# A change to a kernel

A Trainium2 kernel in raw Bass for eight cores. Each change is traced through the code before it is run; then its result is given, and at the end why.

## The inputs

From the reference program:

~~~python
D_MODEL = 1024
BATCH = 1
SEQ = 512
DEPTH = 1
N_META = 16
CHUNK = 64
PAD = CHUNK - N_META
M_HEADS = 4
R_HEADS = 4
HEAD_DIM = D_MODEL // (M_HEADS + R_HEADS)
M_WIDTH = M_HEADS * HEAD_DIM
R_WIDTH = R_HEADS * HEAD_DIM
MIX_WIDTH = M_WIDTH + R_WIDTH
PROJ_WIDTH = 4 * M_WIDTH + 4 * R_WIDTH + 2 * M_HEADS
PEER_HEADS = 8
PEER_KEYS = 128
PEER_EXPERTS = PEER_KEYS * PEER_KEYS
PEER_TOPK = 16
PEER_QDIM = 256
PEER_TOKEN_BLOCK = 256
ROPE_BASE = 10000.0
EPS = 1e-6
kernel_name = "hymba_mlstm_retnet_peer_block"
F32 = jnp.float32
_drawn_inputs = setup_inputs
def setup_inputs(seed: int = 0) -> dict:
    key = jax.random.key(seed)
    ks = jax.random.split(key, 16)
    nrm = jax.random.normal
    x = nrm(ks[0], (BATCH, SEQ, D_MODEL), F32)
    meta_tokens = nrm(ks[1], (N_META, D_MODEL), F32)
    norm1_w = 1.0 + 0.01 * nrm(ks[2], (DEPTH, D_MODEL), F32)
    w_in = nrm(ks[3], (DEPTH, D_MODEL, PROJ_WIDTH), F32) * D_MODEL ** -0.5
    i_bias = 0.1 * nrm(ks[4], (DEPTH, M_HEADS), F32)
    f_bias = jnp.linspace(3.0, 6.0, M_HEADS, dtype=F32)[None, :] + 0.01 * nrm(ks[5], (DEPTH, M_HEADS), F32)
    gate_bias = jnp.concatenate([i_bias, f_bias], axis=-1)
    m_norm_w = 1.0 + 0.01 * nrm(ks[6], (DEPTH, M_WIDTH), F32)
    r_norm_w = 1.0 + 0.01 * nrm(ks[7], (DEPTH, R_WIDTH), F32)
    w_out = nrm(ks[8], (DEPTH, MIX_WIDTH, D_MODEL), F32) * MIX_WIDTH ** -0.5
    norm2_w = 1.0 + 0.01 * nrm(ks[9], (DEPTH, D_MODEL), F32)
    peer_w_query = nrm(ks[10], (DEPTH, D_MODEL, PEER_HEADS * PEER_QDIM), F32) * D_MODEL ** -0.5
    peer_sub_keys = nrm(ks[11], (DEPTH, 2, PEER_KEYS, PEER_QDIM // 2), F32) * (PEER_QDIM // 2) ** -0.5
    peer_w_down = nrm(ks[12], (DEPTH, PEER_EXPERTS, D_MODEL), F32) * D_MODEL ** -0.5
    peer_w_up = nrm(ks[13], (DEPTH, PEER_EXPERTS, D_MODEL), F32) * PEER_HEADS ** -0.5
    final_norm_w = 1.0 + 0.01 * nrm(ks[14], (D_MODEL,), F32)
    return {"x": x, "meta_tokens": meta_tokens, "norm1_w": norm1_w, "w_in": w_in,
            "gate_bias": gate_bias, "m_norm_w": m_norm_w, "r_norm_w": r_norm_w, "w_out": w_out,
            "norm2_w": norm2_w, "peer_w_query": peer_w_query, "peer_sub_keys": peer_sub_keys,
            "peer_w_down": peer_w_down, "peer_w_up": peer_w_up, "final_norm_w": final_norm_w}
def setup_inputs(seed=0):
    import zlib
    import numpy as np
    out = dict(_drawn_inputs(seed))
    spreads = {}
    factors = {'m_norm_w': 23.843, 'r_norm_w': 41.726, 'norm2_w': 21.29, 'final_norm_w': 33.123}
    for name, (base, spread) in spreads.items():
        noise = np.random.default_rng([zlib.crc32(name.encode()), seed]).standard_normal(out[name].shape)
        drawn = base * np.exp(spread * noise) if base else spread * noise
        out[name] = __import__('jax').numpy.asarray(drawn.astype(out[name].dtype))
    for name, factor in factors.items():
        out[name] = (out[name] * factor).astype(out[name].dtype)
    return out
~~~

## The kernel

This version passes the check below. Parts that the changes do not touch are left out, as marked.

~~~python
import math
from contextlib import ExitStack
import concourse.bass as bass
from concourse import mybir
F32 = mybir.dt.float32
F32R = mybir.dt.float32r
F16 = mybir.dt.float16
BF16 = mybir.dt.bfloat16
U32 = mybir.dt.uint32
ALU = mybir.AluOpType
ACT = mybir.ActivationFunctionType
AX = mybir.AxisListType
CORES = 8
P = 128
D = 1024
KD = D // P
SEQ = 512
META = 16
PAD = 16
TOK = PAD + META + SEQ
NQ = SEQ // CORES
MH, RH = 4, 4
NH = MH + RH
HQ = MH * NQ
PH = 8
PAIRS = PH // 2
TOPK = 16
# ... lines 28 to 30 left out
SCALE = P ** -0.5
SMALL = 32
ROWS = [SMALL, P, P, P, P]
KT = len(ROWS)
T0 = [sum(ROWS[:t]) for t in range(KT)]
assert T0[-1] + ROWS[-1] == TOK
OWN = slice(TOK - NQ, TOK)
OWN0 = TOK - NQ - T0[-1]
# ... lines 39 to 46 stand in the diff
G_ROWS = 2 * F_ROW
G_FIRST = TOK // 2
RING = 8
B_Q = 0
B_KM = B_Q + KD + 1
B_KR_LAST = B_KM + MH
B_KR = [B_KM - 1] + list(range(B_KR_LAST, B_KR_LAST + RH - 1))
B_O = B_KR_LAST + RH - 1
B_V = B_O + KD
B_WO = B_V + NH
B_PQ = B_WO + NH
B_END = B_PQ + 4 * PAIRS
# ... lines 59 to 72 stand in the diff
def blocks_used(b):
    return b + 1 if b < B_KM else b if b < B_KR_LAST else b + 1 - RH
def ring_use(b):
    if b < B_V:
# ... lines 77 to 81 left out
def mixer_peer_kernel(nc, x_keys, x_own_in, w_blocks, w_gates, gate_bias, head_gain_in, gain1_in, gain2_in, final_gain,
                      keys_in, consts_in, gate_consts, rope_in, ret_in, w_experts, out):
    ctx = ExitStack()
    with ctx:
        def sb(name, shape, dt=F32, scope=ctx):
            return scope.enter_context(nc.sbuf_tensor(name, shape, dt))
        def sem(name):
            return ctx.enter_context(nc.semaphore(name))
        def share_place(name, *groups):
            made, most = [], 0
            for group in groups:
                with ExitStack() as region:
                    made += [sb(n, shape, dt, region) for n, shape, dt in group]
                most = max(most, sum(math.prod(shape[1:]) * (2 if dt in (F16, BF16) else 4) for n, shape, dt in group))
            sb(name, [P, -(-most // 4)])
            return made
        raw = sb("raw", [P, RING, D])
        ident = sb("ident", [P, P])
        one_row = sb("one_row", [1, P])
        consts = sb("consts", [P, C_END])
# ... lines 102 to 105 left out
        xt_h, xt_l, wv = share_place("xt_place", [("xt_h", [P, KD, TOK], F32R), ("xt_l", [P, KD, TOK], F32R)],
# ... lines 107 to 110 left out
        with ExitStack() as mixer_rows:
            xn_h = sb("xn_h", [P, KT, D], F32R, mixer_rows)
            xn_l = sb("xn_l", [P, KT, D], F32R, mixer_rows)
            with ExitStack() as region:
                xf = sb("xf", [P, KT, D], scope=region)
                gain_row = sb("gain_row", [1, D], scope=region)
                junk = sb("junk", [P, D], scope=region)
                wg = sb("wg", [P, KD, G_ROWS], scope=region)
                wg_split = sb("wg_split", [P, KD, 2, G_ROWS], F32R, region)
            with ExitStack() as region:
                krot = sb("krot", [P, 2, TOK], scope=region)
# ... lines 122 to 128 stand in the diff
                pm_l = sb("pm_l", [P, KT, HQ], F32R, region)
        with ExitStack() as region:
            rows = sb("rows", [P, GRING, 2, D], scope=region)
        pq_early = []
# ... lines 133 to 137 left out
        qp_h, qp_l, paT, gmask, diag, junk2, query_rows, qx, sc = share_place(
# ... lines 139 to 149 left out
        eidx = sb("eidx", [P, PAIRS, TOPK], U32)
        dist = sb("dist", [P, PAIRS, TOPK])
        expd = sb("expd", [P, PAIRS, TOPK])
        den = sb("den", [P, PAIRS, 2])
# ... lines 154 to 174 stand in the diff
        hstat = sb("hstat", [P, 2, 4, 2])
        rden = sb("rden", [P, 2])
        ps = ctx.enter_context(nc.psum_tensor("ps", [P, 8, 512], F32))
        x_loaded = [sem(f"x_loaded{t}") for t in range(KT)]
        w_loaded = [sem(f"w_loaded{u}") for u in range(RING)]
        gathered = [sem(f"gathered{s}") for s in range(GRING)]
        first_loaded, wg_loaded, const_loaded, rope_loaded, table_loaded = (
            sem(n) for n in ("first_loaded", "wg_loaded", "const_loaded", "rope_loaded", "table_loaded"))
        res_loaded, stored = sem("res_loaded"), sem("stored")
        ident_ready, gain_spread = sem("ident_ready"), sem("gain_spread")
        pq_loaded = [sem(f"pq_loaded{i}") for i in range(PAIRS)]
        q_rows_ready, q_tr = sem("q_rows_ready"), sem("q_tr")
        wv_loaded = [sem(f"wv_loaded{g}") for g in range(2)]
# ... lines 188 to 199 stand in the diff
        y_done = sem("y_done")
        query_read, q_turned, doubled, hg_doubled = (sem(n) for n in ("query_read", "q_turned", "doubled", "hg_doubled"))
        best_routed, qx_ready, sc_done, sc_ready, sc_used = (sem(n) for n in ("best_routed", "qx_ready", "sc_done", "sc_ready", "sc_used"))
        dist_ready, exp_ready, routed, dotted, gated, diag_ready, added = (
            sem(n) for n in ("dist_ready", "exp_ready", "routed", "dotted", "gated", "diag_ready", "added"))
        h_squared, h_summed, y_squared, y_summed, f_r, f_dve = (
            sem(n) for n in ("h_squared", "h_summed", "y_squared", "y_summed", "f_r", "f_dve"))
        block = ctx.enter_context(nc.Block())
        def per_head(ap):
            return ap.rearrange("p (h q) -> p h q", q=NQ)
# ... lines 210 to 215 left out
        def tile_cols(t):
            return slice(T0[t], T0[t] + ROWS[t])
# ... lines 218 to 223 left out
        def pair(j):
            return slice(j * P, (j + 1) * P)
        def token_half(n):
            return xt2[:, 2 * n:2 * n + 2, :, :].rearrange("p j a q -> p (j a q)"), ps[:, 1 + 2 * n, 0:2 * P]
        def turned_query(i, half):
            at = (2 + i % 2) * P
            return ps[:, 2 + half, at:at + P]
# ... lines 231 to 236 stand in the diff
        def _(sp):
            def load_block(b):
                n = ring_use(b)
                if n >= RING:
                    before = RINGED[n - RING]
                    if before in B_KR:
                        sp.wait_ge(k_lo, B_KR.index(before) + 1)
# ... lines 244 to 264 left out
            sp.dma_start(consts[:, :], consts_in).then_inc(const_loaded, 16)
            sp.dma_start(gconst[:, :], gate_consts).then_inc(const_loaded, 16)
            for b in range(B_KM, B_KR_LAST):
                load_block(b)
# ... lines 269 to 275 stand in the diff
            for b in range(B_O + 1, B_V):
                load_block(b)
            sp.wait_ge(k_done, RH)
            for h in range(NH):
                sp.dma_start(wv[:, h, :], w_blocks[B_V + h, :, :]).then_inc(wv_loaded[h // MH], 16)
            sp.dma_start(h_res[:, :], x_own_in).then_inc(res_loaded, 16)
            sp.dma_start(gain2[:, :], gain2_in).then_inc(res_loaded, 16)
            sp.dma_start(fgain[:, :], final_gain).then_inc(res_loaded, 16)
            for b in range(B_WO, B_PQ):
                load_block(b)
# ... lines 286 to 293 stand in the diff
            sp.wait_ge(pa_done, 2 * (KD // 2))
            load_queries(1)
            sp.wait_ge(w_used, blocks_used(B_WO - 1))
            load_queries(3)
            sp.wait_ge(f_dve, 1)
            sp.dma_start(out[:, 0:512], hg[0:NQ, 0:512]).then_inc(stored, 16)
            sp.wait_ge(stored, 32)
        @block.gpsimd
        def _(pool):
            def split_low(h):
                pool.wait_ge(k_hi, h + 1)
                nc.gpsimd.tensor_tensor(wk_l[:, h % 2, :], raw[:, ring_use(B_KR[h]) % RING, :], wk_h[:, h % 2, :].bitcast(F32),
                                        ALU.subtract).then_inc(k_lo, 1)
            nc.gpsimd.memset(one_row[:, :], 1.0).then_inc(ident_ready, 1)
            nc.gpsimd.memset(ident[:, :], 1.0).then_inc(ident_ready, 1)
            for n, way in enumerate((1, -1)):
                pool.wait_ge(ident_ready, n + 2)
                nc.gpsimd.affine_select(out=ident[:, :], in_=ident[:, :], compare_op=ALU.is_ge, fill=0.0, base=0,
# ... lines 312 to 323 stand in the diff
                i, k = divmod(n, TOPK)
                if n == 0:
                    pool.wait_ge(best_routed, 1)
                if n == 1 or (n and k % TOP8 == 0):
                    pool.wait_ge(routed, 2 * i + k // TOP8 + 1)
                if 2 * n == PQ_SLOT[1]:
                    pool.wait_ge(w_used, blocks_used(B_PQ + 7))
# ... lines 331 to 336 left out
        def _(act):
            own = [0]
            def link(ins):
                own[0] += 1
                ins.then_inc(act_step, 1)
                act.wait_ge(act_step, own[0])
# ... lines 343 to 356 left out
            def high_rows(n):
                t = NORM_OF[n]
                act.wait_ge(nt_xn, n + 1)
                if t == 0:
                    nc.scalar.copy(xn_h[SECOND_ROWS, t, :], xf[FIRST_ROWS, t, :])
                nc.scalar.copy(xn_h[0:ROWS[t], t, :], xf[0:ROWS[t], t, :]).then_inc(xn_hi, 1)
            def split_high(h):
                b = ring_use(B_KR[h])
                act.wait_ge(w_loaded[b % RING], 16 * (b // RING + 1))
                if h >= 2:
                    act.wait_ge(k_done, h - 1)
                nc.scalar.copy(wk_h[:, h % 2, :], raw[:, b % RING, :]).then_inc(k_hi, 1)
# ... lines 369 to 379 left out
            high_xt(2)
            token_rstd(4)
            high_xt(3)
# ... lines 383 to 415 stand in the diff
                nc.scalar.copy(*weighted_bank(g, b)).then_inc(pa_ready, 1)
            def head_rstd(g):
                act.wait_ge(mean_ready, g + 1)
                for j in range(2):
                    last = nc.scalar.activation(hsq[:, g, pair(j)], hx[:, g, pair(j)], ACT.Square, bias=hstat[:, g, 1, j:j + 1],
                                                accum_out=hstat[:, g, 2, j:j + 1])
                link(last)
                link(nc.scalar.activation(hstat[:, g, 2, :], hstat[:, g, 2, :], ACT.Ln, bias=EPS, scale=1.0 / P))
                nc.scalar.activation(hstat[:, g, 3, :], hstat[:, g, 2, :], ACT.Exp, scale=-0.5).then_inc(hr_ready, 1)
# ... lines 425 to 447 stand in the diff
                act.wait_ge(w_used, blocks_used(B_PQ + 4 * i + 3))
                nc.scalar.copy(query_rows[:, i % 2, :], ps[:, 4 + i % 2, 0:2 * P]).then_inc(query_read, 1)
                for half in range(2):
                    act.wait_ge(q_turned, 2 * i + half + 1)
                    nc.scalar.copy(qx[:, i % 2, half * P:(half + 1) * P], turned_query(i, half)).then_inc(qx_ready, 1)
# ... lines 453 to 501 left out
        def _(dve):
# ... lines 503 to 508 left out
            def link(ins):
                step(ins)
                behind()
# ... lines 512 to 533 left out
            low_xt(2)
            norm_rows(4)
            low_xt(3)
# ... lines 537 to 542 stand in the diff
            dve.wait_ge(const_loaded, 32)
            g_parts = ((slice(0, G_FIRST), 6), (slice(G_FIRST, TOK), 7))
            for dst, bank in g_parts:
                for gate, row in ((gf, F_ROW), (gi, 0)):
                    part = slice(row, row + MH)
                    last = nc.vector.tensor_scalar(gate[:, dst], ps[part, bank, 0:dst.stop - dst.start], gb[part, :], None, ALU.add)
            link(last)
            for dst, bank in g_parts:
                for gate, row in ((gf, F_ROW), (gi, 0)):
                    part = slice(G_ROWS + row, G_ROWS + row + MH)
                    last = nc.vector.tensor_tensor(gate[:, dst], gate[:, dst], ps[part, bank, 0:dst.stop - dst.start], ALU.add)
            link(last)
            nc.vector.scalar_tensor_tensor(gt, gf, -1.0, gf, ALU.mult, ALU.min).then_inc(g_an, 1)
            link(nc.vector.memset(one, 1.0))
            dve.wait_ge(g_ln, 1)
            link(nc.vector.scalar_tensor_tensor(gf, gf, 0.0, gt, ALU.min, ALU.subtract))
            link(nc.vector.tensor_tensor(gf, gf, live, ALU.mult))
            link(nc.vector.tensor_tensor_scan(gt, one, gf, 0.0, ALU.mult, ALU.add))
# ... lines 561 to 567 stand in the diff
                dve.wait_ge(qp_hi, b + 1)
                nc.vector.tensor_tensor(two_tiles(qp_l, b), ps[:, QP_BANK + b, :], two_tiles(qp_h, b).bitcast(F32), ALU.subtract).then_inc(qp_lo, 1)
            def turn_keys(h):
# ... lines 571 to 579 stand in the diff
                link(nc.vector.tensor_tensor(halves(krot[:, slot, :]), src, halves(rope[:, 0, :]), ALU.mult))
# ... lines 581 to 600 stand in the diff
            for src, dst in ((high, low), (low, high)):
                nc.vector.tensor_tensor(per_head(tmp[dst, 0, :]), per_head(qT[src, 1, :]),
                                        rope[src, 1, OWN].unsqueeze(1).broadcast_to([P // 2, RH, NQ]), ALU.mult)
# ... lines 604 to 621 stand in the diff
                    values = ps[:, V_BANK[g], pair(j)]
                    scale, by = (rden[:, j:j + 1], og[:, 0, pair(j)]) if g == 0 else (1.0, consts[:, C_ONE:C_ONE + P])
                    last = nc.vector.scalar_tensor_tensor(hx[:, g, pair(j)], values, scale, by, ALU.mult, ALU.mult, accum_out=hstat[:, g, 0, j:j + 1])
                link(last)
                nc.vector.tensor_scalar(hstat[:, g, 1, :], hstat[:, g, 0, :], -1.0 / P, None, ALU.mult).then_inc(mean_ready, 1)
                dve.wait_ge(mean_ready, g + 1)
                for j in range(2):
                    scale = head_gain[:, 0, pair(j)] if g == 0 else og[:, 1, pair(j)]
                    last = nc.vector.scalar_tensor_tensor(tmp[:, g, pair(j)], hx[:, g, pair(j)], hstat[:, g, 1, j:j + 1], scale, ALU.add, ALU.mult)
                step(last)
            def head_outputs(g):
                dve.wait_ge(hr_ready, g + 1)
# ... lines 634 to 660 stand in the diff
            head_outputs(1)
            dve.wait_ge(res_loaded, 48)
            dve.wait_ge(w_used, blocks_used(B_PQ - 1))
            for half in range(2):
                cols = slice(half * 2 * P, (half + 1) * 2 * P)
                nc.vector.tensor_tensor(h_gained[:, cols], ps[:, 0, cols], gain2[:, cols], ALU.mult).then_inc(hg_ready, 1)
# ... lines 667 to 752 left out
        def _(pe):
            def three(out_ap, stat, mov, first=True, last=True):
                for i, (s_, m_) in enumerate(((stat[0], mov[0]), (stat[0], mov[1]), (stat[1], mov[0]))):
                    ins = nc.tensor.matmul(out_ap, s_, m_, start=first and i == 0, stop=last and i == 2)
                return ins
            def block_of(b):
# ... lines 759 to 762 left out
                if b >= B_PQ:
                    i, part = divmod(b - B_PQ, 4)
# ... lines 765 to 768 left out
            def own_columns_times(b0, bank, ks):
                for k in ks:
                    w = block_of(b0 + k)
                    for half in range(2):
                        ins = nc.tensor.matmul(column_tile(bank, half), xq[:, k, :], w[:, half * 512:(half + 1) * 512], start=k == 0, stop=k == KD - 1)
                    ins.then_inc(w_used, 1)
# ... lines 775 to 803 left out
            pe.wait_ge(wg_lo, 1)
            pe.wait_ge(nt_lo, KT)
            for bank, cols in ((6, slice(0, G_FIRST)), (7, slice(G_FIRST, TOK))):
                for k in range(KD):
                    for n, part in enumerate((xt_h, xt_l)):
# ... lines 809 to 825 stand in the diff
            ins.then_inc(q_tr, 1)
            retention_keys(0)
# ... lines 828 to 887 stand in the diff
                        pe.wait_ge(*before[k])
                    w = slice(k * P, (k + 1) * P)
                    at = (k % 2) * HQ
                    out_ap = ps[:, PX_BANKS[g][k // 2], at:at + HQ]
                    nc.tensor.matmul(out_ap, xn_h[STACK, 0, w], p_h[STACK, 0, :], start=True, stop=False)
                    for t in range(1, KT):
                        ins = three(out_ap, (xn_h[:, t, w], xn_l[:, t, w]), (p_h[:, t, :], p_l[:, t, :]), False, t == KT - 1)
                    if k % 2 == 1:
                        ins.then_inc(pa_done, 1)
# ... lines 897 to 907 left out
            def turn_heads(g):
                pe.wait_ge(yn_ready, g + 1)
                for j in range(2):
                    ins = nc.tensor.transpose(ps[:, Y_BANK, g * HQ + j * P:g * HQ + (j + 1) * P], tmp[:, g, pair(j)], ident[:, :])
                ins.then_inc(y_tr, 1)
            def residual(bank):
                for half in range(2):
# ... lines 915 to 930 stand in the diff
            turn_heads(0)
            pe.wait_ge(res_loaded, 48)
            residual(0)
# ... lines 934 to 976 left out
            for half in range(2):
                part = slice(half * NQ, (half + 1) * NQ)
# ... lines 979 to 987 left out
            for n in range(PAIRS * TOPK):
                last = n == PAIRS * TOPK - 1
# ... lines 990 to 995 left out
            nc.tensor.matmul(ps[:, 7, 0:1], consts[:, C_MASK:C_MASK + 2 * NQ], sums[:, KT + 2:KT + 3], start=True, stop=True).then_inc(y_summed, 1)
def shape_constants(np):
    f32 = np.float32
    consts = np.zeros((P, C_END), f32)
    half = P // 2
    consts[:, C_ONE:C_ONE + P] = 1.0
# ... lines 1002 to 1013 stand in the diff
        front = PAD + NQ * (CORES - 1 - c)
        g = np.zeros((MH, TOK + MH * P), f32)
        g[:, front:TOK] = 1.0
        for h in range(MH):
            g[h, TOK + h * P:TOK + (h + 1) * P] = 1.0
        gate_consts.append(g)
        pos = (np.arange(TOK) - front).astype(f32)
        ang = np.tile((pos[None, :] * inv[:, None]).astype(f32).astype(np.float64), (2, 1))
# ... lines 1022 to 1028 stand in the diff
    import concourse.bacc as bacc
    from concourse.bass_utils import run_bass_kernel_spmd
    def columns(w):
        w = np.asarray(w)
# ... lines 1033 to 1040 left out
    part = [w_in0[:, n * MH * P:(n + 1) * MH * P] for n in range(8)]
# ... lines 1042 to 1047 left out
    consts, ret, gate_consts, rope = shape_constants(np)
# ... lines 1049 to 1079 left out
~~~

## The check

Each version is built for the chip and then run in the instruction-level simulator with its race detector on. The run must end, and the outputs must be finite and agree with the reference within bounds. A version can fail by a data race, a semaphore race, a deadlock, NaN or inf, wrong values, a read of memory that it has not written, or a refusal by the build. The simulator fills memory that was never written with NaN and refuses most reads of bytes that still belong to an earlier tile. The race detector takes semaphore waits and drains, with what follows from them, as order. Queue order serves between TensorE's matmuls and transposes, except in the row-tile case below; on another engine it does not order a compute instruction's write after an earlier compute instruction's read, whatever the distance. It also counts as data races, when nothing orders them, two engines on one PSUM bank and 32-partition quadrant, reads included; two matmuls from different row tiles of one tiling mode into one bank and quadrant; and two Pool instructions in which different Q7 cores both read or both write the same 16 partitions, the cores being counted from each operand's start partition. A wait on an engine's compute instruction covers its earlier compute instructions. Most reads of SBUF or PSUM bytes last written under another tensor's name are refused, padding included.

## Change 1, to the kernel above

~~~diff
--- before.py
+++ after.py
@@ -39,8 +39,12 @@
 FIRST_ROWS, SECOND_ROWS, THIRD_ROWS = (slice(n * SMALL, (n + 1) * SMALL) for n in range(3))
 STACK = slice(0, 3 * SMALL)
 BIG = slice(1, KT)
-S_AT = [(7, 0), (4, 0), (4, HQ), (5, 0), (5, HQ)]
-S_ORDER = [1, 2, 3, 4, 0]
+S_BANK = [4, 6]
+U_BANK = [0, 2]
+OWN_AT = 288
+R_BANK = [4, 0]
+TURN_BANK = 6
+TURN_SMALL = 4
 KHALF = TOK // 2
 NORM_OF = [KT - 1] + list(range(KT - 1))
 F_ROW = 32
@@ -59,14 +63,15 @@
 C_ONE = 0
 C_MASK = P
 C_IOTA = C_MASK + 2 * NQ
-C_END = C_IOTA + TOPK
+C_PAST = C_IOTA + TOPK
+C_END = C_PAST + NQ
 GRING = 9
 DRING = 4
 QP_BANK = 4
-PX_BANKS = [[0, 1, 2, 3], [4, 5, 7, 3]]
-O_BANK = 6
+PX_BANKS = [[2, 3, 0, 1], [5, 7, 6, 4]]
+O_BANK = 5
 V_BANK = [2, 1]
-Y_BANK = 6
+Y_BANK = 3
 PQ_SLOT = [14, 10]
 def gather_at(i, k):
     return i * TOPK + k
@@ -122,7 +127,7 @@
                 pr_h = sb("pr_h", [P, KT, HQ], F32R, region)
                 pr_l = sb("pr_l", [P, KT, HQ], F32R, region)
                 kshift = sb("kshift", [P, 2, TOK], scope=region)
-                prob = sb("prob", [P, KT, HQ], scope=region)
+                prob = sb("prob", [P, 2, TOK], scope=region)
                 with ExitStack() as inner:
                     g_rows = sb("g_rows", [MH, 4, TOK], scope=inner)
                 pm_h = sb("pm_h", [P, KT, HQ], F32R, region)
@@ -154,21 +159,21 @@
         dots = sb("dots", [P, PAIRS, TOPK])
         acts = sb("acts", [P, PAIRS, TOPK])
         gates = sb("gates", [P, PAIRS, TOPK])
-        gconst, ret, sc_rest, cand, cand_rest, eq, pick = share_place(
-            "ret_place", [("gconst", [MH, TOK + MH * P], F32)], [("ret", [P, KT, HQ], F32)],
+        gconst, sc_rest, cand, cand_rest, eq, pick = share_place(
+            "gconst_place", [("gconst", [MH, TOK + MH * P], F32)],
             [("sc_rest", [P, 2, NKEY], F32), ("cand", [P, TOPK, TOPK], F32), ("cand_rest", [P, TOPK * TOPK], F32),
              ("eq", [P, 2, 2 * TOP8, TOPK], F16), ("pick", [P, 2, 2 * TOP8, TOPK], F16)])
         rope, xt2, y = share_place("rope_place", [("rope", [P, 2, TOK], F32)], [("xt2", [P, KD // 2, 2, NQ], F32), ("y", [P, NH, NQ], F32)])
         xq = sb("xq", [P, KD, NQ])
-        ones_r = sb("ones_r", [P, P], F32R)
+        ret = sb("ret", [P, 2, TOK])
         gb = sb("gb", [G_ROWS, 1])
         own_rows = sb("own_rows", [MH, 2, NQ])
-        u_col = sb("u_col", [P, KT, MH])
+        own_col = sb("own_col", [P, 4])
         qT = sb("qT", [P, 2, HQ])
         qrot = sb("qrot", [P, HQ])
         tmp = sb("tmp", [P, 2, HQ])
-        floor_bc = sb("floor_bc", [P, HQ])
-        hden = sb("hden", [P, HQ])
+        hsum = sb("hsum", [P, 2])
+        hden = sb("hden", [P, 2])
         og = sb("og", [P, 2, HQ])
         hx = sb("hx", [P, 2, HQ])
         hsq = sb("hsq", [P, 2, HQ])
@@ -188,12 +193,12 @@
         w_used, k_hi, k_lo, k_done, k_turned = (sem(n) for n in ("w_used", "k_hi", "k_lo", "k_done", "k_turned"))
         act_step, dve_step = sem("act_step"), sem("dve_step")
         nt_r, nt_xn, nt_tr, nt_hi, nt_lo, own_xn, own_tr, xq_act, xq_dve, xn_hi, xn_split = (sem(n) for n in ("nt_r", "nt_xn", "nt_tr", "nt_hi", "nt_lo", "own_xn", "own_tr", "xq_act", "xq_dve", "xn_hi", "xn_split"))
-        wg_hi, wg_lo, g_mm, g_an, g_ln, g_u, g_fl, bc_done = (sem(n) for n in ("wg_hi", "wg_lo", "g_mm", "g_an", "g_ln", "g_u", "g_fl", "bc_done"))
-        ones_ready, d_pre, d_exp, d_mask, floor_ready = (sem(n) for n in ("ones_ready", "d_pre", "d_exp", "d_mask", "floor_ready"))
+        wg_hi, wg_lo, g_mm, g_an, g_ln, g_u = (sem(n) for n in ("wg_hi", "wg_lo", "g_mm", "g_an", "g_ln", "g_u"))
+        u_done, d_exp, floor_ready, qr_done, qr_ready = (sem(n) for n in ("u_done", "d_exp", "floor_ready", "qr_done", "qr_ready"))
         q_ready, qp_done, qp_hi, qp_lo, rot_ready = (sem(n) for n in ("q_ready", "qp_done", "qp_hi", "qp_lo", "rot_ready"))
-        s_done, p_ready, p_hi, p_lo, sr_done, pr_ready, pr_hi, pr_lo = (sem(n) for n in ("s_done", "p_ready", "p_hi", "p_lo", "sr_done", "pr_ready", "pr_hi", "pr_lo"))
-        den_done, den_read, den_ready, den_turned, pa_done, pa_ready = (
-            sem(n) for n in ("den_done", "den_read", "den_ready", "den_turned", "pa_done", "pa_ready"))
+        s_done, p_ready, p_turned, p_hi, p_lo, sr_done, pr_ready, pr_turned, pr_hi, pr_lo = (
+            sem(n) for n in ("s_done", "p_ready", "p_turned", "p_hi", "p_lo", "sr_done", "pr_ready", "pr_turned", "pr_hi", "pr_lo"))
+        pa_done, pa_ready = sem("pa_done"), sem("pa_ready")
         o_ready, mean_ready, hr_ready, yn_ready, y_tr, y_ready = (
             sem(n) for n in ("o_ready", "mean_ready", "hr_ready", "yn_ready", "y_tr", "y_ready"))
         hg_ready, h_ready, n2_tr, xt2_first, xt2_second = (sem(n) for n in ("hg_ready", "h_ready", "n2_tr", "xt2_first", "xt2_second"))
@@ -231,6 +236,13 @@
         def column_tile(bank, half):
             return ps[half * NQ:(half + 1) * NQ, bank, :]
         q_rows = hx[:, :, :].rearrange("p g n -> p (g n)")
+        query_part = [ap[:, :, :].rearrange("p g n -> p (g n)") for ap in (hx, tmp, hsq, og)]
+        def halves(ap):
+            return ap.rearrange("p (c n) -> p c n", c=2)
+        def both(bank):
+            return ps[:, bank:bank + 2, 0:KHALF]
+        turned_big = ps[:, TURN_BANK:TURN_BANK + 2, :].rearrange("p b (t n) -> p (b t) n", n=HQ)
+        turned_small = ps[FIRST_ROWS, TURN_SMALL, 0:HQ]
         def two_tiles(ap, b):
             return ap[:, 2 * b:2 * b + 2, :].rearrange("p k n -> p (k n)")
         @block.sync
@@ -269,7 +281,6 @@
             sp.dma_start(rope[:, :, :], rope_in).then_inc(rope_loaded, 16)
             for b in range(B_KR_LAST, B_O + 1):
                 load_block(b)
-            sp.wait_ge(bc_done, 1)
             sp.dma_start(ret[:, :, :], ret_in).then_inc(table_loaded, 16)
             sp.dma_start(head_gain[:, :, :], head_gain_in).then_inc(table_loaded, 16)
             sp.dma_start(keys_t[:, :, :], keys_in).then_inc(table_loaded, 16)
@@ -286,8 +297,7 @@
             def load_queries(i):
                 for n in range(4):
                     sp.dma_start(query_place(i)[:, n, :], w_blocks[B_PQ + 4 * i + n, :, :]).then_inc(pq_loaded[i], 16)
-            sp.wait_ge(den_done, 1)
-            sp.wait_ge(pr_lo, 2)
+            sp.wait_ge(pa_done, KD // 2)
             load_queries(0)
             sp.wait_ge(w_used, blocks_used(B_V + MH - 1))
             load_queries(2)
@@ -312,12 +322,6 @@
                                         pattern=[[way, P]], channel_multiplier=-way).then_inc(ident_ready, 1)
             split_low(0)
             split_low(1)
-            pool.wait_ge(const_loaded, 32)
-            nc.gpsimd.tensor_copy(ones_r[:, :], consts[:, C_ONE:C_ONE + P]).then_inc(ones_ready, 1)
-            pool.wait_ge(d_exp, 2)
-            last = prob[:, KT - 1, :]
-            nc.gpsimd.affine_select(out=per_head(last), in_=per_head(last), compare_op=ALU.is_ge, fill=0.0, base=OWN0,
-                                    pattern=[[0, MH], [1, NQ]], channel_multiplier=-1).then_inc(d_mask, 1)
             split_low(2)
             split_low(3)
             for n in range(PAIRS * TOPK):
@@ -383,33 +387,40 @@
             act.wait_ge(wg_loaded, 32)
             nc.scalar.copy(wg_split[:, :, 0, :], wg[:, :, :]).then_inc(wg_hi, 1)
             high_xt(4)
+            for n in range(3):
+                high_rows(n)
             act.wait_ge(w_used, KD)
             nc.scalar.copy(q_rows, ps[:, 4, :]).then_inc(q_rows_ready, 1)
             split_high(0)
-            high_rows(0)
+            high_rows(3)
+            high_rows(4)
             act.wait_ge(q_tr, 1)
             nc.scalar.copy(qT[:, :, :].rearrange("p g (h q) -> p h g q", q=NQ), ps[:, 5, :].rearrange("p (h g q) -> p h g q", g=2, q=NQ)).then_inc(q_ready, 1)
-            for n in range(1, KT):
-                high_rows(n)
+            split_high(1)
             act.wait_ge(g_an, 1)
             link(nc.scalar.activation(g_rows[:, 2, :], g_rows[:, 2, :], ACT.Exp))
             nc.scalar.activation(g_rows[:, 2, :], g_rows[:, 2, :], ACT.Ln, bias=1.0).then_inc(g_ln, 1)
-            split_high(1)
+            for b in range(4):
+                act.wait_ge(qr_done, b + 1)
+                nc.scalar.copy(query_part[b], ps[:, QP_BANK + b, :]).then_inc(qr_ready, 1)
             for b in range(4):
                 high_qp(b)
-            act.wait_ge(g_u, 1)
-            nc.scalar.activation(own_rows[:, 1, :], own_rows[:, 1, :], ACT.Exp, scale=-1.0).then_inc(g_fl, 1)
-            act.wait_ge(bc_done, 1)
-            nc.scalar.copy(floor_bc[:, :], ps[:, 6, HQ:2 * HQ]).then_inc(floor_ready, 1)
-            act.wait_ge(d_pre, 1)
-            nc.scalar.activation(prob[:, BIG, :], prob[:, BIG, :], ACT.Exp, scale=-1.0).then_inc(d_exp, 1)
-            nc.scalar.activation(prob[FIRST_ROWS, 0, :], prob[FIRST_ROWS, 0, :], ACT.Exp, scale=-1.0).then_inc(d_exp, 1)
-            def high_probs(dst, ready, done):
-                act.wait_ge(ready, 1)
-                nc.scalar.copy(dst[:, BIG, :], prob[:, BIG, :]).then_inc(done, 1)
-                act.wait_ge(ready, 2)
+            split_high(2)
+            def decay(j):
+                act.wait_ge(u_done, j + 1)
+                if j == 0:
+                    act.wait_ge(xn_split, KT)
+                nc.scalar.activation(halves(prob[:, j, :]), both(U_BANK[j]), ACT.Exp, bias=own_col[:, j:j + 1]).then_inc(d_exp, 1)
+            act.wait_ge(u_done, 1)
+            link(nc.scalar.copy(own_col[:, 0:2], ps[:, 1, OWN_AT:OWN_AT + 2]))
+            nc.scalar.activation(own_col[:, 2:4], ps[:, 1, OWN_AT + 2:OWN_AT + 4], ACT.Exp, scale=-1.0).then_inc(floor_ready, 1)
+            decay(0)
+            decay(1)
+            def high_probs(dst, turned, done):
+                act.wait_ge(turned, 1)
+                nc.scalar.copy(dst[:, BIG, :], turned_big).then_inc(done, 1)
                 for part in (THIRD_ROWS, FIRST_ROWS):
-                    ins = nc.scalar.copy(dst[part, 0, :], prob[FIRST_ROWS, 0, :])
+                    ins = nc.scalar.copy(dst[part, 0, :], turned_small)
                 ins.then_inc(done, 1)
             def read_weighted(g, b):
                 act.wait_ge(pa_done, 4 * g + b + 1)
@@ -425,23 +436,22 @@
             def read_heads(g):
                 act.wait_ge(y_tr, g + 1)
                 nc.scalar.copy(y[:, g * MH:(g + 1) * MH, :].rearrange("p h q -> p (h q)"), ps[:, Y_BANK, g * HQ:(g + 1) * HQ]).then_inc(y_ready, 1)
-            split_high(2)
-            high_probs(pm_h, p_ready, p_hi)
             split_high(3)
+            high_probs(pm_h, p_turned, p_hi)
             act.wait_ge(w_used, blocks_used(B_V - 1))
             nc.scalar.activation(og[:, :, :].rearrange("p g n -> p (g n)"), ps[:, O_BANK, :], ACT.Exp, scale=-1.0)
             nc.scalar.copy(tmp[:, 1, :], ps[:, O_BANK, HQ:2 * HQ]).then_inc(o_ready, 1)
-            high_probs(pr_h, pr_ready, pr_hi)
-            for b in range(KD // 2):
-                read_weighted(0, b)
-            act.wait_ge(den_done, 1)
-            nc.scalar.activation(hden[:, :], ps[:, 0, 0:HQ], ACT.Abs).then_inc(den_read, 1)
+            read_weighted(0, 0)
+            read_weighted(0, 1)
+            high_probs(pr_h, pr_turned, pr_hi)
+            read_weighted(0, 2)
+            read_weighted(0, 3)
             read_weighted(1, 0)
             head_rstd(0)
             read_weighted(1, 1)
-            read_heads(0)
             read_weighted(1, 2)
             read_weighted(1, 3)
+            read_heads(0)
             head_rstd(1)
             read_heads(1)
             def read_query(i):
@@ -537,6 +547,11 @@
             dve.wait_ge(wg_hi, 1)
             nc.vector.tensor_tensor(wg_split[:, :, 1, :], wg[:, :, :], wg_split[:, :, 0, :].bitcast(F32), ALU.subtract).then_inc(wg_lo, 1)
             low_xt(4)
+            for n, t in enumerate(NORM_OF):
+                r = ROWS[t]
+                dve.wait_ge(xn_hi, n + 1)
+                low_rows = xn_h[THIRD_ROWS, t, :] if t == 0 else xn_l[:, t, :]
+                nc.vector.tensor_tensor(low_rows, xf[0:r, t, :], xn_h[0:r, t, :].bitcast(F32), ALU.subtract).then_inc(xn_split, 1)
             gi, gf, gt, one = (g_rows[:, n, :] for n in range(4))
             live = gconst[:, 0:TOK]
             dve.wait_ge(g_mm, 1)
@@ -561,7 +576,7 @@
             link(nc.vector.tensor_tensor(gi, gi, gt, ALU.subtract))
             link(nc.vector.tensor_tensor(gi, gi, live, ALU.mult))
             link(nc.vector.tensor_tensor_scan(gf, one, gi, 0.0, ALU.mult, ALU.max))
-            nc.vector.tensor_copy(own_rows[:, 0, :], gf[:, OWN])
+            nc.vector.tensor_scalar(own_rows[:, 0, :], gf[:, OWN], -1.0, None, ALU.mult)
             nc.vector.tensor_tensor(own_rows[:, 1, :], gf[:, OWN], gt[:, OWN], ALU.add).then_inc(g_u, 1)
             low, high = slice(0, P // 2), slice(P // 2, P)
             def low_qp(b):
@@ -571,9 +586,7 @@
                 slot = h % 2
                 dve.wait_ge(k_done, h + 1)
                 if h >= 2:
-                    dve.wait_ge(sr_done, h - 1)
-                def halves(ap):
-                    return ap.rearrange("p (c n) -> p c n", c=2)
+                    dve.wait_ge(sr_done, 1)
                 src = ps[:, 2 * slot:2 * slot + 2, 0:KHALF]
                 for a, b in ((high, low), (low, high)):
                     nc.vector.tensor_tensor(halves(kshift[b, slot, :]), src[a], halves(rope[a, 1, :]), ALU.mult)
@@ -581,20 +594,6 @@
                 nc.vector.tensor_tensor(krot[:, slot, :], krot[:, slot, :], kshift[:, slot, :], ALU.add).then_inc(k_turned, 1)
             for b in range(4):
                 low_qp(b)
-            for n, t in enumerate(NORM_OF):
-                r = ROWS[t]
-                dve.wait_ge(xn_hi, n + 1)
-                low_rows = xn_h[THIRD_ROWS, t, :] if t == 0 else xn_l[:, t, :]
-                nc.vector.tensor_tensor(low_rows, xf[0:r, t, :], xn_h[0:r, t, :].bitcast(F32), ALU.subtract).then_inc(xn_split, 1)
-            dve.wait_ge(floor_ready, 1)
-            nc.vector.tensor_copy(u_col[FIRST_ROWS, 0, :], ps[FIRST_ROWS, 7, HQ:HQ + MH])
-            link(nc.vector.tensor_copy(u_col[:, BIG, :].rearrange("p t h -> p (t h)"), ps[:, 7, HQ + MH:HQ + KT * MH]))
-            dve.wait_ge(xn_split, KT)
-            for t in range(KT):
-                r = ROWS[t]
-                last = nc.vector.tensor_tensor(per_head(prob[0:r, t, :]), per_head(ps[0:r, 6, 0:HQ]),
-                                               u_col[0:r, t, :].unsqueeze(2).broadcast_to([r, MH, NQ]), ALU.subtract)
-            last.then_inc(d_pre, 1)
             dve.wait_ge(rope_loaded, 16)
             turn_keys(0)
             dve.wait_ge(q_ready, 1)
@@ -604,18 +603,21 @@
             link(nc.vector.tensor_tensor(per_head(qrot[:, :]), per_head(qT[:, 1, :]), rope[:, 0, OWN].unsqueeze(1).broadcast_to([P, RH, NQ]), ALU.mult))
             nc.vector.tensor_tensor(qrot[:, :], qrot[:, :], tmp[:, 0, :], ALU.add).then_inc(rot_ready, 1)
             turn_keys(1)
-            def weigh_scores(weights, ready):
-                for t in S_ORDER:
-                    bank, at = S_AT[t]
-                    r = ROWS[t]
-                    ins = nc.vector.scalar_tensor_tensor(prob[0:r, t, :], ps[0:r, bank, at:at + HQ], SCALE, weights[0:r, t, :], ALU.mult, ALU.mult)
-                    if t in (KT - 1, 0):
-                        ins.then_inc(ready, 1)
+            past = consts[:, C_PAST:C_PAST + NQ]
+            def weigh_memory(j):
+                dve.wait_ge(d_exp, j + 1)
+                link(nc.vector.tensor_tensor(prob[:, j, OWN], prob[:, j, OWN], past, ALU.mult))
+                dve.wait_ge(s_done, j + 1)
+                nc.vector.scalar_tensor_tensor(halves(prob[:, j, :]), both(S_BANK[j]), SCALE, halves(prob[:, j, :]), ALU.mult, ALU.mult,
+                                               accum_out=hsum[:, j:j + 1]).then_inc(p_ready, 1)
+            def weigh_retention(j):
+                dve.wait_ge(sr_done, j + 1)
+                nc.vector.scalar_tensor_tensor(halves(ret[:, j, :]), both(R_BANK[j]), SCALE, halves(ret[:, j, :]), ALU.mult, ALU.mult).then_inc(pr_ready, 1)
             def low_probs(dst_h, dst_l, done_h, done_l):
                 dve.wait_ge(done_h, 1)
-                nc.vector.tensor_tensor(dst_l[:, BIG, :], prob[:, BIG, :], dst_h[:, BIG, :].bitcast(F32), ALU.subtract).then_inc(done_l, 1)
+                nc.vector.tensor_tensor(dst_l[:, BIG, :], turned_big, dst_h[:, BIG, :].bitcast(F32), ALU.subtract).then_inc(done_l, 1)
                 dve.wait_ge(done_h, 2)
-                nc.vector.tensor_tensor(dst_h[SECOND_ROWS, 0, :], prob[FIRST_ROWS, 0, :], dst_h[FIRST_ROWS, 0, :].bitcast(F32), ALU.subtract).then_inc(done_l, 1)
+                nc.vector.tensor_tensor(dst_h[SECOND_ROWS, 0, :], turned_small, dst_h[FIRST_ROWS, 0, :].bitcast(F32), ALU.subtract).then_inc(done_l, 1)
             def head_sums(g):
                 dve.wait_ge(w_used, blocks_used(B_V + MH * (g + 1) - 1))
                 for j in range(2):
@@ -634,27 +636,25 @@
                 behind()
                 nc.vector.tensor_tensor(by_pair(tmp[:, g, :]), by_pair(tmp[:, g, :]), hstat[:, g, 3, :].unsqueeze(2).broadcast_to([P, 2, P]),
                                         ALU.mult).then_inc(yn_ready, 1)
-            dve.wait_ge(s_done, KT)
-            dve.wait_ge(d_exp, 2)
-            dve.wait_ge(d_mask, 1)
-            weigh_scores(prob, p_ready)
+            weigh_memory(0)
+            weigh_memory(1)
+            dve.wait_ge(table_loaded, 48)
+            weigh_retention(0)
+            turn_keys(2)
+            dve.wait_ge(floor_ready, 1)
+            dve.wait_ge(p_ready, 2)
+            link(nc.vector.scalar_tensor_tensor(hden[:, :], hsum[:, :], -1.0, hsum[:, :], ALU.mult, ALU.max))
+            link(nc.vector.tensor_tensor(hden[:, :], hden[:, :], own_col[:, 2:4], ALU.max))
+            link(nc.vector.reciprocal(rden[:, :], hden[:, :]))
             low_probs(pm_h, pm_l, p_hi, p_lo)
-            for h in range(2, RH):
-                turn_keys(h)
-            dve.wait_ge(table_loaded, 48)
-            dve.wait_ge(sr_done, RH)
-            dve.wait_ge(p_lo, 2)
-            weigh_scores(ret, pr_ready)
-            low_probs(pr_h, pr_l, pr_hi, pr_lo)
+            turn_keys(3)
+            weigh_retention(1)
             dve.wait_ge(o_ready, 1)
             link(nc.vector.tensor_scalar(og[:, :, :], og[:, :, :], 1.0, None, ALU.add))
             link(nc.vector.reciprocal(og[:, :, :], og[:, :, :]))
             link(nc.vector.tensor_tensor(og[:, 1, :], og[:, 1, :], tmp[:, 1, :], ALU.mult))
             link(nc.vector.tensor_tensor(og[:, 1, :], og[:, 1, :], head_gain[:, 1, :], ALU.mult))
-            dve.wait_ge(den_read, 1)
-            nc.vector.tensor_tensor(hden[:, :], hden[:, :], floor_bc[:, :], ALU.max).then_inc(den_ready, 1)
-            dve.wait_ge(den_turned, 1)
-            link(nc.vector.reciprocal(rden[:, :], ps[:, 0, HQ:HQ + 2]))
+            low_probs(pr_h, pr_l, pr_hi, pr_lo)
             head_sums(0)
             head_outputs(0)
             head_sums(1)
@@ -809,17 +809,19 @@
                         ins = nc.tensor.matmul(ps[0:2 * G_ROWS, bank, 0:cols.stop - cols.start], wg_split[:, k, :, :].rearrange("p a g -> p (a g)"),
                                                part[:, k, cols], start=k == n == 0, stop=k == KD - 1 and n == 1)
             ins.then_inc(g_mm, 1)
-            def retention_keys(h):
+            def retention_keys(h, cs=range(2)):
                 pe.wait_ge(k_lo, h + 1)
                 if h >= 2:
                     pe.wait_ge(k_turned, h - 1)
-                for c in range(2):
+                    pe.wait_ge(d_exp, h - 1)
+                for c in cs:
                     cols = slice(c * KHALF, (c + 1) * KHALF)
                     for k in range(KD):
                         w = slice(k * P, (k + 1) * P)
                         ins = three(ps[:, 2 * (h % 2) + c, 0:KHALF], (wk_h[:, h % 2, w], wk_l[:, h % 2, w]), (xt_h[:, k, cols], xt_l[:, k, cols]),
                                     k == 0, k == KD - 1)
-                ins.then_inc(k_done, 1)
+                if cs[-1] == 1:
+                    ins.then_inc(k_done, 1)
             pe.wait_ge(q_rows_ready, 1)
             for h in range(MH):
                 ins = nc.tensor.transpose(ps[:, 5, h * P:(h + 1) * P], q_rows[:, h * P:(h + 1) * P], ident[:, :])
@@ -828,60 +830,77 @@
             turned = [block_of(B_KM + h) for h in range(MH)]
             pe.wait_ge(q_ready, 1)
             pe.wait_ge(g_an, 1)
+            for j in range(2):
+                for half in range(2):
+                    for odd in range(2):
+                        h = 2 * j + odd
+                        ins = nc.tensor.matmul(column_tile(QP_BANK + 2 * j + half, odd), qT[:, 0, h * NQ:(h + 1) * NQ], turned[h][:, half * 512:(half + 1) * 512],
+                                               start=True, stop=True)
+                    ins.then_inc(qr_done, 1)
+            retention_keys(1, range(0, 1))
+            pe.wait_ge(qr_done, 4)
+            pe.sem_inc(w_used, MH)
+            pe.wait_ge(qr_ready, 4)
             for k in range(KD):
-                for h in range(MH):
-                    at = (k % 2) * HQ + h * NQ
-                    ins = nc.tensor.matmul(ps[:, QP_BANK + k // 2, at:at + NQ], turned[h][:, k * P:(k + 1) * P], qT[:, 0, h * NQ:(h + 1) * NQ],
-                                           start=True, stop=True)
+                for j in range(2):
+                    at = (k % 2) * HQ + j * P
+                    part, in_part = query_part[2 * j + k // 4], slice(k % 4 * P, (k % 4 + 1) * P)
+                    ins = nc.tensor.transpose(ps[:, QP_BANK + k // 2, at:at + P], part[:, in_part], ident[:, :])
                 if k % 2 == 1:
                     ins.then_inc(qp_done, 1)
-            pe.wait_ge(qp_done, KD // 2)
-            pe.sem_inc(w_used, MH)
-            retention_keys(1)
-            pe.wait_ge(g_u, 1)
+            retention_keys(1, range(1, 2))
+            def memory_scores(j):
+                for c in range(2):
+                    cols = slice(c * KHALF, (c + 1) * KHALF)
+                    for k in range(KD):
+                        ins = three(ps[:, S_BANK[j] + c, 0:KHALF], (qp_h[:, k, pair(j)], qp_l[:, k, pair(j)]), (xt_h[:, k, cols], xt_l[:, k, cols]),
+                                    k == 0, k == KD - 1)
+                ins.then_inc(s_done, 1)
+            def spread_gates(j):
+                pe.wait_ge(k_turned, j + 1)
+                if j == 0:
+                    pe.wait_ge(g_u, 1)
+                    for odd in range(2):
+                        part = slice(odd * NQ, (odd + 1) * NQ)
+                        for n in range(2):
+                            at = OWN_AT + 2 * n
+                            nc.tensor.matmul(ps[part, 1, at:at + 2], own_rows[:, n, :], ident[0:MH, odd:MH:2], start=True, stop=True)
+                at = TOK + 2 * j * P + NQ
+                for c in range(2):
+                    ins = nc.tensor.matmul(ps[:, U_BANK[j] + c, 0:KHALF], gconst[:, at:at + P], g_rows[:, 0, c * KHALF:(c + 1) * KHALF], start=True, stop=True)
+                ins.then_inc(u_done, 1)
+            def retention_scores(j):
+                if j == 0:
+                    pe.wait_ge(rot_ready, 1)
+                    pe.wait_ge(p_ready, 1)
+                else:
+                    pe.wait_ge(k_turned, RH)
+                for c in range(2):
+                    for odd in range(2):
+                        h = 2 * j + odd
+                        ins = nc.tensor.matmul(ps[odd * NQ:(odd + 1) * NQ, R_BANK[j] + c, 0:KHALF], qrot[:, h * NQ:(h + 1) * NQ],
+                                               krot[:, odd, c * KHALF:(c + 1) * KHALF], start=True, stop=True)
+                ins.then_inc(sr_done, 1)
+            def turn_probs(rows_of, turned_done):
+                for t in range(KT):
+                    for j in range(2):
+                        out_ap = turned_small[:, pair(j)] if t == 0 else turned_big[:, t - 1, pair(j)]
+                        ins = nc.tensor.transpose(out_ap, rows_of[:, j, tile_cols(t)], ident[:, :])
+                ins.then_inc(turned_done, 1)
             pe.wait_ge(const_loaded, 32)
             pe.wait_ge(qp_lo, 4)
-            for t in range(KT):
-                nc.tensor.transpose(ps[0:ROWS[t], 7, HQ + t * MH:HQ + (t + 1) * MH], g_rows[:, 0, tile_cols(t)], ident[0:MH, 0:MH])
-            pe.wait_ge(g_fl, 1)
-            for n in range(2):
-                for h in range(MH):
-                    at = n * HQ + h * NQ
-                    ins = nc.tensor.matmul(ps[:, 6, at:at + NQ], gconst[:, TOK + h * P:TOK + (h + 1) * P], own_rows[:, n, :], start=True, stop=True)
-            ins.then_inc(bc_done, 1)
-            for t in S_ORDER:
-                if t == 0:
-                    pe.wait_ge(d_pre, 1)
-                bank, at = S_AT[t]
-                cols = tile_cols(t)
-                for k in range(KD):
-                    ins = three(ps[0:ROWS[t], bank, at:at + HQ], (xt_h[:, k, cols], xt_l[:, k, cols]), (qp_h[:, k, :], qp_l[:, k, :]),
-                                k == 0, k == KD - 1)
-                ins.then_inc(s_done, 1)
-            def retention_scores(h):
-                pe.wait_ge(k_turned, h + 1)
-                if h == 0:
-                    pe.wait_ge(rot_ready, 1)
-                    pe.wait_ge(p_ready, 2)
-                for t in range(KT):
-                    bank, at = S_AT[t]
-                    ins = nc.tensor.matmul(ps[0:ROWS[t], bank, at + h * NQ:at + (h + 1) * NQ], krot[:, h % 2, tile_cols(t)],
-                                           qrot[:, h * NQ:(h + 1) * NQ], start=True, stop=True)
-                ins.then_inc(sr_done, 1)
+            memory_scores(0)
+            spread_gates(0)
+            memory_scores(1)
+            spread_gates(1)
+            retention_scores(0)
             retention_keys(2)
-            retention_scores(0)
+            retention_keys(3)
+            pe.wait_ge(p_ready, 2)
+            pe.wait_ge(pr_ready, 1)
+            turn_probs(prob, p_turned)
+            own_columns_times(B_O, O_BANK, range(KD))
             retention_scores(1)
-            retention_keys(3)
-            retention_scores(2)
-            own_columns_times(B_O, O_BANK, range(KD))
-            retention_scores(3)
-            def denominators():
-                high_low = slice(0, SECOND_ROWS.stop)
-                nc.tensor.matmul(ps[:, 0, 0:HQ], ones_r[high_low, :], pm_h[high_low, 0, :], start=True, stop=False)
-                for t in range(1, KT):
-                    for n, part in enumerate((pm_h, pm_l)):
-                        ins = nc.tensor.matmul(ps[:, 0, 0:HQ], ones_r[:, :], part[:, t, :], start=False, stop=t == KT - 1 and n == 1)
-                ins.then_inc(den_done, 1)
             def weighted_tokens(g, p_h, p_l, ks, before={}):
                 for k in ks:
                     if k in before:
@@ -915,16 +934,12 @@
                     nc.tensor.matmul(column_tile(bank, half), ident[:, half * NQ:(half + 1) * NQ], h_res[:, :], start=True, stop=False)
             pe.wait_ge(xn_split, KT)
             pe.wait_ge(p_lo, 2)
-            weighted_tokens(0, pm_h, pm_l, range(KD))
-            pe.wait_ge(ones_ready, 1)
-            pe.wait_ge(pa_ready, 1)
-            denominators()
+            weighted_tokens(0, pm_h, pm_l, range(KD // 2))
+            pe.wait_ge(pr_ready, 2)
+            turn_probs(ret, pr_turned)
+            weighted_tokens(0, pm_h, pm_l, range(KD // 2, KD))
             pe.wait_ge(pr_lo, 2)
             weighted_tokens(1, pr_h, pr_l, range(2))
-            pe.wait_ge(den_ready, 1)
-            for j in range(2):
-                ins = nc.tensor.matmul(ps[:, 0, HQ + j:HQ + j + 1], hden[0:1, pair(j)], consts[0:1, C_ONE:C_ONE + 1], start=True, stop=True)
-            ins.then_inc(den_turned, 1)
             pe.wait_ge(o_ready, 1)
             head_values(0)
             weighted_tokens(1, pr_h, pr_l, range(2, KD))
@@ -1002,12 +1017,12 @@
     for p in range(P):
         consts[p, C_MASK + p % NQ] = consts[p, C_MASK + NQ + p % NQ] = 1.0
     consts[:, C_IOTA:C_IOTA + TOPK] = np.arange(TOPK)
-    ret = np.zeros((P, KT, RH, NQ), f32)
-    for t in range(KT):
-        gap = np.arange(TOK - NQ, TOK)[None, :] - (T0[t] + np.arange(ROWS[t]))[:, None]
-        for h in range(RH):
-            lg = math.log1p(-2.0 ** (-5.0 - h))
-            ret[:ROWS[t], t, h] = np.where(gap >= 0, np.exp(lg * np.maximum(gap, 0)), 0.0)
+    consts[:, C_PAST:C_PAST + NQ] = np.arange(NQ)[None, :] <= np.arange(P)[:, None] % NQ
+    ret = np.zeros((2, NQ, RH // 2, TOK), f32)
+    gap = np.arange(TOK - NQ, TOK)[:, None] - np.arange(TOK)[None, :]
+    for h in range(RH):
+        lg = math.log1p(-2.0 ** (-5.0 - h))
+        ret[h % 2, :, h // 2] = np.where(gap >= 0, np.exp(lg * np.maximum(gap, 0)), 0.0)
     gate_consts, rope = [], []
     inv = (f32(10000.0) ** (-np.arange(half, dtype=f32) / f32(half))).astype(f32)
     for c in range(CORES):
@@ -1022,7 +1037,7 @@
         sin = np.sin(ang)
         sin[half:] *= -1.0
         rope.append(np.stack([np.cos(ang), sin], axis=1).astype(f32))
-    return consts, ret.reshape(P, KT, HQ), gate_consts, rope
+    return consts, ret.reshape(P, RH // 2, TOK), gate_consts, rope
 def kernel(x, meta_tokens, norm1_w, w_in, gate_bias, m_norm_w, r_norm_w, w_out, norm2_w,
            peer_w_query, peer_sub_keys, peer_w_down, peer_w_up, final_norm_w):
     import numpy as np
~~~

### Trace

1. Hunks in order.
- Constants: `S_BANK`, `U_BANK`, `R_BANK`, `TURN_*`, `OWN_AT`; `C_PAST` widens `consts` by 64; PX, O and Y banks move.
- Buffers: `prob` and `ret` become `[P, 2, TOK]`, `ret` leaves the gconst place; `own_col`, `hsum` are new, `hden` shrinks; `ones_r`, `u_col`, `floor_bc` go.
- Semaphores: `qr_*`, `u_done`, `p_turned`, `pr_turned` come; `bc_done`, `d_pre`, `d_mask`, `den_*` go.
- Views `query_part`, `halves`, `both`, `turned_big`, `turned_small`.
- SP: `bc_done` wait removed; `load_queries(0)` waits on `pa_done` 4.
- Pool: `ones_r` copy and mask removed.
- ACT and DVE: row splits move earlier; decay, own columns, new weighing, reordered reads.
- PE: row-major query products, transposes, scores with queries on partitions.
- Host: `past` and `ret` tables.

2. Query product. Bank 4+2j+half receives head 2j on partitions 0-63 and head 2j+1 on 64-127. Banks 4 and 5 were released by `q_rows_ready` and `q_ready`, 6 and 7 by `g_an`. `qr_done` b+1 gates the copy to `query_part[b]`; PE waits `qr_ready` 4 before it transposes back. For k=5, j=1 the source is part 3, columns 128:256, and the output is bank 6, columns 384:512. Head h lands at h*64, the old layout.

3. Do the borrowed `hx`, `tmp`, `hsq`, `og` have live readers? `q_rows` is `hx`, and ACT passed `q_tr` first. DVE next writes `tmp[:, 0]` after `low_qp(3)`, whose `qp_hi` 4 follows `qp_done` 4, so the PE reads are over. ACT writes `og` after the same chain. `w_used` rises by 4 after `qr_done` 4, so the ring slots are free.

4. `dve.wait_ge(xn_split, KT)` went from before `turn_keys(0)`. `krot` and `kshift` lie over `xf`, which DVE itself reads in the row splits. Queue order would not order that write after the read. But the splits now precede the gate code, whose `link(last)` waits on later DVE instructions, and a wait covers earlier ones. The ACT reads are covered by `xn_hi` 5. `prob` also lies over `xf`: `decay(0)` waits `xn_split` KT. Covered.

5. Overlay bytes inside the region: `krot` 0-4352, `pr_h` to 9472, `pr_l` to 14592, `kshift` to 18944, `prob` to 23296, then `g_rows` to 32000 or `pm_h`/`pm_l` to 33536. `xf` ends at 20480, `gain_row` at 24576, `junk` at 28672, `wg` and `wg_split` follow. `g_rows` is written after `g_mm`, when these have been consumed. `pm_h` is written after `p_turned`, which PE gives after its last `g_rows` read. No stale read appears.

6. Gates. `at = TOK+64` for j=0 takes 64 ones columns of head 0 and 64 of head 1; j=1 takes heads 2 and 3 from TOK+320. `ident[0:4, odd:4:2]` picks heads odd and odd+2 of `own_rows`. The columns land at bank 1, 288:292, beside 0:272; a later `start` clears bits, not data, by the Trainium skill's PSUM page. ACT computes exp(u-m) with bias `own_col[:, j]`, after the `link` that wrote it.

7. Does inf times 0 appear, since the mask is now a product? `past` zeroes s>q after the exp. Over 64 tokens u-m grows by the forget logs, about 0.05 a step at bias 3 with unit noise, plus input-gate noise: around ten, far below 88. Finite. `past` is s <= p%64, matching the partition order odd*64+q. Padding keys have zero scores, so `hsum` is unaffected; absolute value, floor and reciprocal follow with links.

8. PSUM through the scores. Memory 0 writes 4,5 after `qp_lo` 4. Gates 0 write 0,1 after `k_turned` 1. Memory 1 writes 6,7. Gates 1 write 2,3 after `k_turned` 2. Retention 0 writes 4,5 after `p_ready` 1. Keys 2 write 0,1 after `d_exp` 1, keys 3 write 2,3 after `d_exp` 2. `turn_probs(prob)` writes 6,7 and 4 after `p_ready` 2 and `pr_ready` 1. O writes 5 after `pr_ready` 1. Retention 1 writes 0,1 after `k_turned` 4. Each write follows its last reader.

9. Can ACT and DVE meet on a turned bank? ACT copies 6,7 and raises `p_hi` 1; DVE then reads 6,7 while ACT reads 4; DVE takes 4 after `p_hi` 2. The two are apart. Each DVE subtraction has one PSUM and one SBUF input, which is legal.

10. `krot` reuse: `turn_keys(2)` and `(3)` wait `sr_done` 1, when heads 0 and 1 have both been read. `retention_scores(1)` waits `k_turned` 4. The table `[P, 2, TOK]` is ordered (h%2, q, h//2), agreeing with row odd and slot j.

11. Weighted sums: g=0 uses 2,3, then 0,1 after `pr_ready` 2. `turn_probs(ret)` rewrites 6,7,4 after `p_lo` 2. g=1 starts at bank 5 after `pr_lo` 2, which follows `pr_hi` and so ACT's earlier O read; then 7,6,4, whose turned values DVE has read. V banks 2 and 1 and Y bank 3 held g=0 sums; the body of `head_values` with its waits is left out, and its `paT` input implies those reads.

12. Deadlock test. `k_lo` 4 needs `split_high(3)` after `decay(1)`; `decay(1)` needs `spread_gates(1)`, before keys 3 on PE. ACT reads weighted banks 0 and 1, then `high_probs(pr)`: PE gives `pa_done` 2 and then `pr_turned` from `pr_ready` 2, which DVE reaches without ACT's later work. `low_probs(pr)` needs `o_ready`, earlier on ACT. `read_heads(0)` now follows all g=1 reads, and PE turns heads after those products. No cycle.

13. `load_queries(0)`: slot 14 of the rows area gives bytes 57344-73728, or region 16384-32768, if `PQ_SLOT` counts 4 KiB half rows: `kshift`, `prob`, `pm_*`. `pa_done` 4 ends the `pm` reads and follows the `prob` transposes; `k_turned` 4 before it ends `kshift`. Ordered. `ret` no longer shares with gconst, so dropping `bc_done` is harmless.

14. Space: `ret` +4352, `consts` +256, small columns about +24, minus 512, 80, 1024, 1024: about 2 KiB more. The gconst place stays near 5120 because of its second group, taking `NKEY` as 128. The total cannot be formed.

15. The forecast is a pass. The riskiest new access is `turn_keys(0)` writing over `xf`, closed by the gate code's `link(last)`. Remaining doubt lies in the left-out `head_values` and residual waits, and in the space.

Verdict before the run: it passes the check (chance of passing: 82 in 100).

### Result

The version passed the check. It also gave the right result on a Trainium2 chip.

## Why change 1 passed

A near version failed with a data race:

~~~text
PsumBankConflict: PSUM bank conflict (core 0): PE WRITE(ps) and the earlier Activation READ(ps) both use PSUM bank 1, partitions 0-31, and nothing orders them: the earlier instruction is Activation instruction #46 and engine PE is only synchronized with Activation instructions through #45.
Prior Instruction I-525 : ACT Activation out=[dt.float32@own_col_set+2:[[4, 128], [1, 2]]] in=[dt.float32@ps_set+802:[[4096, 128], [1, 2]], 0, -1, 0] func=ActivationFunctionType.Exp  update:S[floor_ready]++1
[cut]
~~~

From that version to this one:

~~~diff
--- before.py
+++ after.py
@@ -414,6 +414,6 @@
             act.wait_ge(u_done, 1)
             link(nc.scalar.copy(own_col[:, 0:2], ps[:, 1, OWN_AT:OWN_AT + 2]))
+            nc.scalar.activation(own_col[:, 2:4], ps[:, 1, OWN_AT + 2:OWN_AT + 4], ACT.Exp, scale=-1.0).then_inc(floor_ready, 1)
             decay(0)
-            nc.scalar.activation(own_col[:, 2:4], ps[:, 1, OWN_AT + 2:OWN_AT + 4], ACT.Exp, scale=-1.0).then_inc(floor_ready, 1)
             decay(1)
             def high_probs(dst, turned, done):
~~~

The tightest place is PSUM bank 1. `spread_gates(0)` puts the own-column gates at `OWN_AT` there, and ACT reads them twice: the `link` copy into `own_col[:, 0:2]`, then the `Exp` into `own_col[:, 2:4]`. PE next writes banks 0 and 1 in `retention_keys(2)`, and the wait that covers ACT's reads is `pe.wait_ge(d_exp, h - 1)`, that is `d_exp` 1, raised by `decay(0)`. A wait on an engine's compute instruction covers its earlier compute instructions (the stated check), so the floor `Exp` is covered only because it stands in front of `decay(0)`.

The near version had it behind `decay(0)`. Its message fits: the prior instruction is the `Exp` from `ps_set+802` (512 + 288 + 2) into `own_col_set+2`, updating `floor_ready`, ACT #46, while PE was synchronized only through #45, which would be `decay(0)`. The PE write is not named; it is likely the first matmul of `retention_keys(2)` into bank 1. No other PE wait covers that read: `k_turned` 1 and 2 come from `turn_keys(0)` and `turn_keys(1)`, which DVE issues before it waits for any `d_exp`, `p_ready` 1 brings no more of ACT than `d_exp` 1, and DVE waits for `floor_ready` only after `turn_keys(2)`. The Trainium skill's PSUM page makes the bank and 32-partition quadrant, not the address, the unit that must be guarded.

The trace in hindsight. The forecast was right, but the decisive order went unproved. Step 8 ends "Each write follows its last reader", yet its list for banks 0,1 gives only `d_exp` 1 and never places the floor `Exp` against `decay(0)`; the statement is true here, and the same wording would have passed the near version. Step 15 put the risk at `turn_keys(0)` over `xf` instead; that access is covered as step 4 says.

Step 11 rested on the unprinted body of `head_values`, step 13 on an assumed unit for `PQ_SLOT`, step 14 on an assumed `NKEY` and an incomplete total. The pass settles the space, the hang question and those waits in the simulator; the separate chip run gave the right result.

To carry over. When one engine reads a PSUM bank several times and the next writer waits on a single semaphore, check that every one of those reads is issued at or before the instruction that raises it, the small side reads included.
